# A change to a kernel

A Trainium2 kernel in raw Bass. Each change is traced through the code before it is run; then its result is given, and at the end why.

## The inputs

From the reference program:

~~~python
D_MODEL = 2048
BATCH = 1
SEQ = 256
DEPTH = 1
GRID_W = 64
CTX_LEN = 256
HEAD_DIM = 128
N_Q_HEADS = 16
N_KV_HEADS = 4
Q_PER_KV = N_Q_HEADS // N_KV_HEADS
ATTN_WIDTH = N_Q_HEADS * HEAD_DIM
KV_WIDTH = N_KV_HEADS * HEAD_DIM
N_FOURIER_GROUPS = 4
FOURIER_GROUP_DIM = 256
FOURIER_WIDTH = N_FOURIER_GROUPS * FOURIER_GROUP_DIM
N_BRANCHES = 2
Q_END = ATTN_WIDTH
K_END = Q_END + KV_WIDTH
V_END = K_END + KV_WIDTH
F_END = V_END + FOURIER_WIDTH
IN_WIDTH = F_END + N_BRANCHES * D_MODEL
D_FF = 4 * D_MODEL
N_MOD = 6
Q_BLOCK = 128
ROPE_THETA = 10000.0
ROPE_AXIS_PAIRS = HEAD_DIM // 4
EPS = 1e-6
kernel_name = 'hybrid_gqa_fnet_adaln_prefix_block'
_drawn_inputs = setup_inputs
def setup_inputs(seed: int = 0) -> dict:
    key = jax.random.key(seed)
    ks = jax.random.split(key, 17)
    def nrm(k, shape, scale):
        return jax.random.normal(k, shape, dtype=jnp.float32) * scale
    return {
        'x': nrm(ks[0], (BATCH, SEQ, D_MODEL), 1.0),
        'c': nrm(ks[1], (BATCH, D_MODEL), 1.0),
        'ctx': nrm(ks[2], (BATCH, CTX_LEN, D_MODEL), 1.0),
        'c_ctx': nrm(ks[3], (D_MODEL,), 1.0),
        'w_ada': nrm(ks[4], (DEPTH, D_MODEL, N_MOD * D_MODEL), 0.5 * D_MODEL ** -0.5),
        'b_ada': nrm(ks[5], (DEPTH, N_MOD * D_MODEL), 0.02),
        'norm1_g': 1.0 + nrm(ks[6], (DEPTH, D_MODEL), 0.02),
        'w_in': nrm(ks[7], (DEPTH, D_MODEL, IN_WIDTH), D_MODEL ** -0.5),
        'q_norm_g': 1.0 + nrm(ks[8], (DEPTH, HEAD_DIM), 0.02),
        'k_norm_g': 1.0 + nrm(ks[9], (DEPTH, HEAD_DIM), 0.02),
        'w_attn_o': nrm(ks[10], (DEPTH, ATTN_WIDTH, D_MODEL), ATTN_WIDTH ** -0.5),
        'w_fourier': nrm(ks[11], (DEPTH, FOURIER_WIDTH, D_MODEL), FOURIER_WIDTH ** -0.5),
        'w_out': nrm(ks[12], (DEPTH, D_MODEL, D_MODEL), D_MODEL ** -0.5),
        'norm2_g': 1.0 + nrm(ks[13], (DEPTH, D_MODEL), 0.02),
        'w1': nrm(ks[14], (DEPTH, D_MODEL, D_FF), D_MODEL ** -0.5),
        'w2': nrm(ks[15], (DEPTH, D_FF, D_MODEL), D_FF ** -0.5),
        'final_norm_g': 1.0 + nrm(ks[16], (D_MODEL,), 0.02),
    }
def setup_inputs(seed=0):
    import zlib
    import numpy as np
    out = dict(_drawn_inputs(seed))
    spreads = {}
    factors = {'ctx': 6.324,
     'norm1_g': 8.0,
     'q_norm_g': 8.0,
     'k_norm_g': 8.0,
     'norm2_g': 5.904,
     'final_norm_g': 2.914}
    for name, (base, spread) in spreads.items():
        noise = np.random.default_rng([zlib.crc32(name.encode()), seed]).standard_normal(out[name].shape)
        drawn = base * np.exp(spread * noise) if base else spread * noise
        out[name] = jnp.asarray(drawn.astype(out[name].dtype))
    for name, factor in factors.items():
        out[name] = (out[name] * factor).astype(out[name].dtype)
    return out
~~~

## The kernel

This version passes the check below. Parts that the changes do not touch are left out, as marked.

~~~python
from contextlib import ExitStack
import numpy as np
import concourse.bass as bass
from concourse import mybir
F32 = mybir.dt.float32
F32R = mybir.dt.float32r
ALU = mybir.AluOpType
ACT = mybir.ActivationFunctionType
AX = mybir.AxisListType
P = 128
D = 2048
T = 256
TB = T // P
KT = D // P
HD = 128
NH = 16
NKV = 4
QPK = NH // NKV
DFF = 4 * D
FW = 1024
FG = 256
NC = 1024
HC = 512
EPS = 1e-6
SCALE = HD ** -0.5
K0, V0, FO0, GA0, GF0 = 2048, 2560, 3072, 4096, 6144
RAW = 8
SPL = 4
AHEAD = 2
CHUNKS = [("K", 8), ("V", 8), ("F", 16), ("Q0", 16), ("Q1", 16), ("GA0", 16), ("GA1", 16),
          ("GF0", 16), ("GF1", 16), ("A0", 16), ("B0", 8), ("A1", 16), ("B1", 8), ("O0", 16), ("O1", 16)]
CI = {name: i for i, (name, _) in enumerate(CHUNKS)}
MODS = ["S0", "C0", "S1", "C1"]
MOD_BANKS = {"S0": (0, 1), "C0": (2, 3), "S1": (4, 7), "C1": (4, 7)}
K_AMONG = {("S1", 9): 1, ("S1", 15): 1}
TILES, _k = [], 0
for _name in MODS:
    for _n in range(KT):
        TILES.append((_name, _n))
        for _ in range(K_AMONG.get((_name, _n), 0)):
            TILES.append(("K", _k))
            _k += 1
MODS_END = len(TILES)
for _name, _n in CHUNKS:
    TILES += [(_name, k) for k in range(_k if _name == "K" else 0, _n)]
LAST = {name: m for m, (name, _) in enumerate(TILES)}
FIRST = {name: TILES.index((name, 0)) for name in LAST}
M1 = len(TILES)
N1 = DFF // NC
M2 = M1 + N1 * KT
N2 = DFF // P * (D // NC)
CI1 = len(CHUNKS)
ADA_COLS = [6, 7, 8, 9, 4, 5, 10, 11]
STREAM = []
ADA_AT = {}
ADA_END = {}
_units, _n = 0.0, 0
for _m, (_name, _k) in enumerate(TILES):
    STREAM.append(("M", _m, 0))
    _units += 0.0 if _m < MODS_END else 2.0 if _name in "KV" else 1.0
    ADA_AT[_m] = []
    while _n < 128 and _n < _units * 0.6:
        ADA_AT[_m].append(_n)
        STREAM.append(("A", _n // KT, _n % KT))
        if _n % KT == KT - 1:
            ADA_END[_m] = _n // KT
        _n += 1
assert _n == 128
S1 = len(STREAM)
STREAM_AT = {("M", m): i for i, (kind, m, _) in enumerate(STREAM) if kind == "M"}
SQX = {8 + 2 * n: n for n in range(4)}
XN = {16 + n: n for n in range(4)}
TAB_K = 21
MOD_COLS = {LAST[name] + (2 if p < 3 else 1): p for p, name in enumerate(MODS)}
XTR = {22 + 2 * n: (("x", "c")[n % 2], n // 2) for n in range(16)}
FOUR1 = {FIRST["Q0"] + 1 + d: d for d in range(8)}
FOUR2 = {FIRST["Q0"] + 9 + g: g for g in range(4)}
KTR = {FIRST["V"] + 6 + t: t for t in range(4)}
ROPE_Q = {FIRST[f"Q{c}"] + 17 + g: (c, g) for c in range(2) for g in range(4)}
QTR = {FIRST[f"Q{c}"] + 19 + g: (c, g) for c in range(2) for g in range(4)}
UNITS = NH * TB
SLOT0 = FIRST["Q1"] + 8
SLOTS = {SLOT0 + 2 * u: u for u in range(UNITS + 3)}
OH = {SLOT0 + 2 * UNITS + 1 + g: g for g in range(4)}
OL = {SLOT0 + 2 * (UNITS + 2) + g: g for g in range(4)}
MTR = {FIRST["B0"] + 10 + g: (0, g) for g in range(4)} | {FIRST["O0"] + 1 + g: (1, g) for g in range(4)}
XS_NOW = 3
G1_LOAD, G2_LOAD, X_LOAD = FIRST["Q0"] + 24, FIRST["A0"] + 4, FIRST["A1"] + 20
ADA_SUM = {m + 1: jc for m, jc in ADA_END.items()}
ADA_SUM = {min(m, M1 - 1): jc for m, jc in ADA_SUM.items()}
MISC = [("vec", 0)]
for _m in range(M1):
    if _m in MOD_COLS:
        MISC.append(("mod", MOD_COLS[_m]))
    if _m in XTR:
        MISC.append(XTR[_m])
    if _m in ADA_SUM:
        MISC += [("ada", ADA_SUM[_m], h) for h in range(1 if ADA_SUM[_m] < 4 else 2)]
    if _m in KTR:
        MISC.append(("k", KTR[_m]))
    if _m in FOUR1:
        MISC.append(("four1", FOUR1[_m]))
    if _m in FOUR2:
        MISC.append(("four2", FOUR2[_m]))
    if _m in QTR:
        MISC.append(("q", QTR[_m]))
    if _m in MTR:
        MISC.append(("m", MTR[_m]))
MISC += [("xs", g) for g in range(8)]
MISC_AT, _uses = {}, {4: 0, 5: 0, 6: 0, 7: 0}
_busy_from = next(i for i, k in enumerate(MISC) if k == ("q", (0, 3))) + 1
_busy_to = next(i for i, k in enumerate(MISC) if k == ("m", (0, 0)))
_turn = 0
for _i, _key in enumerate(MISC):
    if _key[0] in ("vec", "mod", "x", "c"):
        _b = (5, 6)[_i % 2]
    elif _busy_from <= _i < _busy_to:
        _b = 5
    else:
        _b = (5, 6, 7)[_turn % 3]
        _turn += 1
    MISC_AT[_key] = (_b, _uses[_b])
    _uses[_b] += 1
HI = [("f", g) for g in range(4)] + [("o", g) for g in range(4)]
HI += [("m", k) for k in MTR.values()] + [("xs", k) for k in range(KT)]
HI_AT = {key: i + 1 for i, key in enumerate(HI)}
def block_program(nc, x, c, ctx_, c_ctx, w_ada, b_ada, norm1_g, w_in, q_norm_g, k_norm_g,
                  w_attn_o, w_fourier, w_out, norm2_g, w1, w2, final_norm_g,
                  identity, dft, rope_c, rope_s, out):
    with ExitStack() as stack:
        base = (nc.sbuf_base + 63) // 64 * 64
        where = {}
        at = base
        for region, size in [("raw", RAW * NC * 4 // 1024), ("wh", 16), ("wl", 16), ("acc", 8), ("h", 32), ("x", 16), ("c", 32),
                             ("q", 16), ("kv", 16), ("f", 16), ("p", 8), ("g1", 8)]:
            where[region] = at
            at += size * 1024
        small = [at]
        def place(name, shape, dt, region, skip=0):
            return nc.alloc_sbuf_tensor_at(name, shape, dt, offset=where[region] + skip)
        def little(name, shape, dt=F32):
            t = nc.alloc_sbuf_tensor_at(name, shape, dt, offset=small[0])
            n = 4
            for d in shape[1:]:
                n *= d
            small[0] += (n + 31) // 32 * 32
            return t
        raw = place("raw", [P, RAW, NC], F32, "raw")
        wh = place("wh", [P, SPL, NC], F32R, "wh")
        wl = place("wl", [P, SPL, NC], F32R, "wl")
        acc = place("acc", [P, 2, NC], F32, "acc")
# ... lines 152 to 231 left out
        bank = [stack.enter_context(nc.psum_tensor(f"bank{i}", [P, HC], F32)) for i in range(8)]
        def sem(name):
            return stack.enter_context(nc.semaphore(name))
# ... lines 235 to 296 left out
        def misc_wait_full(eng, key):
            b, n = MISC_AT[key]
            eng.wait_ge(misc_full[b], n + 1)
            return bank[b]
        def misc_wait_freed(eng, key):
            b, n = MISC_AT[key]
            eng.wait_ge(misc_free[b], n + 1)
        def wait_bank(eng, ci, last, b):
            if b < 3:
                eng.wait_ge(bank_full, 3 * ci + b + 1)
            else:
                eng.wait_ge(gemm_done, last + 1)
        @block.sync
        def _(sp):
            def slot_free(s):
                if s < RAW:
                    return
                kind, a, k = STREAM[s - RAW]
                if kind == "M":
                    sp.wait_ge(wl_done, a + 1)
                else:
                    sp.wait_ge(mac_step, a * KT + k + 1)
            def tile_source(m):
                name, k = TILES[m]
                r = slice(k * P, (k + 1) * P)
                if name in MODS:
                    chunk = "SC".index(name[0]) * 2 + int(name[1])
                    return w_ada[r, chunk * NC:(chunk + 1) * NC]
                if name in "KV":
                    col = K0 if name == "K" else V0
                    return w_in[2 * k * P:2 * (k + 1) * P, col:col + HC].rearrange("(t p) n -> p t n", p=P)
                col0 = {"F": FO0, "Q0": 0, "Q1": NC, "GA0": GA0, "GA1": GA0 + NC, "GF0": GF0, "GF1": GF0 + NC}
# ... lines 329 to 332 left out
            for s, (kind, a, k) in enumerate(STREAM):
                if kind == "M" and a == G1_LOAD:
                    b, n = MISC_AT["four2", 3]
                    sp.wait_ge(misc_full[b], n + 1)
                    sp.dma_start(g1row[:], b_ada[2 * D:3 * D].partition_broadcast(P)).then_inc(g1_in, 16)
                if kind == "M" and a == G2_LOAD:
                    sp.wait_ge(pv_done, UNITS)
                    sp.dma_start(g2row[:], b_ada[5 * D:6 * D].partition_broadcast(P)).then_inc(g2_in, 16)
                if kind == "M" and a == X_LOAD:
                    sp.wait_ge(gemm_done, LAST["A1"] + 1)
                    sp.dma_start(x1[:], x.rearrange("(b p) n -> p b n", p=P)).then_inc(xr_in, 16)
                slot_free(s)
                if kind == "M":
                    src = tile_source(a)
                else:
                    src = w_ada[k * P:(k + 1) * P, ADA_COLS[a] * NC:(ADA_COLS[a] + 1) * NC]
                dst = raw[:, s % RAW, :]
                if kind == "M" and TILES[a][0] in "KV":
                    dst = dst.rearrange("p (t n) -> p t n", t=2)
                sp.dma_start(dst, src).then_inc(raw_full[s % RAW], 16)
            def load_w1(i, k):
                s = S1 + k
                if isinstance(i, int) and i == 0 and k < RAW:
                    slot_free(s)
                else:
                    sp.wait_ge(wl_done, i * KT + (M1 + k - RAW + 1))
                sp.dma_start(raw[:, s % RAW, :], w1[k * P:(k + 1) * P, bass.ts(i, NC)])\
                    .then_inc(raw_full[s % RAW], 16)
# ... lines 361 to 365 left out
            with nc.sync.Fori(0, N2 // 8) as g:
                for j in range(8):
                    sp.wait_ge(wl_done, g * 8 + (M2 + j - RAW + 1))
                    sp.dma_start(raw[:, (S1 + j) % RAW, :],
                                 w2[bass.ds(g * 512 + (j // 2) * P, P), (j % 2) * NC:(j % 2 + 1) * NC])\
                        .then_inc(raw_full[(S1 + j) % RAW], 16)
            sp.wait_ge(x1_ready, 8)
            sp.dma_start(fgrow[:], final_norm_g.partition_broadcast(P)).then_inc(fg_in, 16)
# ... lines 374 to 384 left out
            def then(ins):
                steps[0] += 1
                ins.then_inc(pool_step, 1)
                pool.wait_ge(pool_step, steps[0])
            def rstd(result, total, mean, width, n):
                then(nc.gpsimd.tensor_scalar(mean, total, 1.0 / width, EPS, ALU.mult, ALU.add))
                return nc.gpsimd.tensor_tensor(result, mean, half_neg[:, 0:n], ALU.pow)
# ... lines 392 to 409 left out
        def _(act):
# ... lines 411 to 434 left out
            def split_hi(m_wait, slot_wait, s, m, n_raw):
                act.wait_ge(raw_full[s % RAW], n_raw)
                if slot_wait is not None:
                    act.wait_ge(gemm_done, slot_wait)
                nc.scalar.activation(wh[:, m % SPL, :], raw[:, s % RAW, :], ACT.Copy).then_inc(wh_done, 1)
            def modulate_hi(k):
                act.wait_ge(gain_ready, 1 if k < 4 else 2)
                for src, dst, vv in ((xhT, hT, 0), (chT, cT, 1)):
                    misc_wait_freed(act, (("x", "c")[vv], k))
                    for f in (2 * k, 2 * k + 1):
                        nc.scalar.activation(dst[0][:, f, :], src[:, f, :], ACT.Identity,
                                             bias=mods[:, 0, f, vv:vv + 1], scale=gain1[:, f, vv:vv + 1])\
                            .then_inc(h_hi, 1)
            def evacuate(name, func, dest, **kw):
                for b in range(4):
                    wait_bank(act, CI[name], LAST[name], b)
                    nc.scalar.activation(dest(b), bank[b][:], func, **kw).then_inc(bank_free, 1)
            def cut(t, col):
                return lambda b: t[:, b % 2, col + b // 2 * HC:col + (b // 2 + 1) * HC]
            def squares(src, junk, total, seen, n):
                for h in range(4):
                    if n + h:
                        act.wait_ge(seen, n + h)
                    nc.scalar.activation(junk(h), src(h), ACT.Square, accum_out=total(h)).then_inc(seen, 1)
            def post(m):
                name, k = TILES[m]
                if m in SQX:
                    n = SQX[m]
# ... lines 463 to 466 left out
                    nc.scalar.activation(junk_x[:], t[:, n % 2, :], ACT.Square, accum_out=ssx[:, n:n + 1])\
                        .then_inc(sqx_ready, 1)
                if name in MODS and k == KT - 1:
                    p = MODS.index(name)
                    act.wait_ge(gemm_done, m + 1)
                    if p:
# ... lines 473 to 518 left out
                    if 0 <= g < 4:
                        if g == 0:
                            act.wait_ge(bank_free, 4 * CI[f"Q{ch}"] + 4)
                            if ch == 0:
                                act.wait_ge(sqk_ready, 16)
                        squares(lambda h: qraw[:, g // 2, (g % 2 * 4 + h) * HD:(g % 2 * 4 + h + 1) * HD],
                                lambda h: qrot[:, g // 2, (g % 2 * 4 + h) * HD:(g % 2 * 4 + h + 1) * HD],
                                lambda h: ssq[:, ch, 4 * g + h:4 * g + h + 1], sqq_ready, 16 * ch + 4 * g)
                if m in QTR:
                    ch, g = QTR[m]
                    b = misc_wait_full(act, ("q", (ch, g)))
                    h0 = 8 * ch + g % 2 * 4
                    nc.scalar.activation(qT[:, h0:h0 + 4, g // 2 * P:(g // 2 + 1) * P],
                                         b[:].rearrange("p (h t) -> p h t", h=4), ACT.Copy)\
                        .then_inc(misc_free[MISC_AT["q", (ch, g)][0]], 1)
                if m in SLOTS:
                    u = SLOTS[m]
                    if u < UNITS:
                        h, t = divmod(u, TB)
                        col = 8 * t + h % 8
                        act.wait_ge(nb_ready, u + 1)
                        if u >= 2:
                            act.wait_ge(pt_full, u - 1)
                        nc.scalar.activation(probs[:, u % 2, :], bank[4][:], ACT.Exp, bias=nb[:, u:u + 1],
                                             scale=qs[:, h // 8, col:col + 1], accum_out=rsum[:, u:u + 1])\
                            .then_inc(exp_done, 1)
                    if 2 <= u < UNITS + 2:
                        w = u - 2
                        act.wait_ge(pt_full, w + 1)
                        if w >= 2:
                            act.wait_ge(pv_done, w - 1)
                        nc.scalar.activation(probsT[:, w % 2, :, :].rearrange("p k q -> p (k q)"), bank[6][:], ACT.Copy)\
                            .then_inc(pt_ready, 1)
                    if 3 <= u:
                        w = u - 3
                        h, t = divmod(w, TB)
                        act.wait_ge(pv_done, w + 1)
                        nc.scalar.activation(oT[:, h, t * P:(t + 1) * P], bank[7][:, 0:P], ACT.Copy)\
                            .then_inc(o_ready, 1)
                for ch in range(2):
                    if m == LAST[f"GA{ch}"]:
                        if ch == 0:
                            misc_wait_full(act, ("q", (1, 3)))
                        evacuate(f"GA{ch}", ACT.Tanh, cut(gateA, ch * NC), scale=0.5)
                    if m == LAST[f"GF{ch}"]:
                        evacuate(f"GF{ch}", ACT.Tanh, cut(gateF, ch * NC), scale=0.5)
                if m in OH:
                    g = OH[m]
                    act.wait_ge(s_done, UNITS)
                    act.wait_ge(o_ready, 8 * (g + 1))
                    nc.scalar.activation(oS[0][:, 4 * g:4 * g + 4, :], oT[:, 4 * g:4 * g + 4, :], ACT.Copy)\
                        .then_inc(hi_done, 1)
                if m in MTR:
                    ch, g = MTR[m]
                    b = misc_wait_full(act, ("m", (ch, g)))
                    f = 8 * ch + 2 * g
                    nc.scalar.activation(mT[0][:, f:f + 2, :].rearrange("p f t -> p (f t)"), b[:], ACT.Copy, scale=0.5)\
                        .then_inc(hi_done, 1)
                for ch in range(2):
                    if m == LAST[f"O{ch}"]:
                        for b in range(4):
                            n = 4 * ch + b
                            act.wait_ge(x1_ready, n + 1)
                            if n:
                                act.wait_ge(sq1_ready, n)
                            nc.scalar.activation(junk_1[:, b, :], cut(x1, ch * NC)(b), ACT.Square,
                                                 accum_out=ss1[:, b % 2, 2 * ch + b // 2:2 * ch + b // 2 + 1])\
                                .then_inc(sq1_ready, 1)
            def modulate2_hi(g):
                b = misc_wait_full(act, ("xs", g))
                for j in range(2):
                    f = 2 * g + j
                    nc.scalar.activation(h2T[0][:, f, :], b[:, j * T:(j + 1) * T], ACT.Identity,
                                         bias=mods2[:, 0, f:f + 1], scale=gain2[:, f:f + 1]).then_inc(hi_done, 1)
            for m, (name, k) in enumerate(TILES):
                if name == "K":
                    modulate_hi(k)
                s = STREAM_AT["M", m]
                split_hi(m, m - SPL + 1 if m >= SPL else None, s, m, 16 * (s // RAW + 1))
                if m >= AHEAD:
                    post(m - AHEAD)
            def hi_1(i, k):
                s = S1 + k
                split_hi(None, i * KT + (M1 + k - SPL + 1), s, k, i * (16 * KT // RAW) + 16 * (s // RAW + 1))
            def hidden(i, g):
                act.wait_ge(hT_full, i * 4 + (g + 1))
                nc.scalar.activation(hid[:, bass.ds(i * 8 + 2 * g, 2), :], bank[4 + g][:].rearrange("p (f t) -> p f t", f=2),
                                     ACT.Square).then_inc(hid_ready, 1)
            for k in range(KT):
                hi_1(0, k)
                if k < AHEAD:
                    post(M1 - AHEAD + k)
                if k == AHEAD - 1:
                    for g in range(XS_NOW):
                        modulate2_hi(g)
                if AHEAD <= k and XS_NOW + k - AHEAD < 8:
                    modulate2_hi(XS_NOW + k - AHEAD)
            with nc.scalar.Fori(1, N1) as i:
                for k in range(KT):
                    hi_1(i, k)
                    if 3 <= k < 7:
                        hidden(i - 1, k - 3)
            def hi_2(g, j):
                s = S1 + j
                if j % 4 == 0:
                    q = j // 4
                    if not (isinstance(g, int) and g == 0):
                        act.wait_ge(gemm_done, g * 8 + (M2 + j - 4))
                    nc.scalar.activation(hidS[0][:, q, :, :], hid[:, bass.ds(g * 4 + 2 * q, 2), :], ACT.Copy)\
                        .then_inc(hs_hi, 1)
                split_hi(None, g * 8 + (M2 + j - SPL + 1), s, j,
                         g * (16 * 8 // RAW) + 16 * ((s + (M2 - M1)) // RAW + 1))
            for j in range(8):
                hi_2(0, j)
                if j == 1:
                    for g in range(4):
                        hidden(N1 - 1, g)
            with nc.scalar.Fori(1, N2 // 8) as g:
                for j in range(8):
                    hi_2(g, j)
            for b in range(8):
                n, half, t = b // 4, b // 2 % 2, b % 2
                act.wait_ge(x2_ready, b + 1)
                if b:
                    act.wait_ge(sq2_ready, b)
                nc.scalar.activation(junk_2[:, b, :], x1[:, t, n * NC + half * HC:n * NC + (half + 1) * HC], ACT.Square,
                                     accum_out=ss2[:, t, 2 * n + half:2 * n + half + 1]).then_inc(sq2_ready, 1)
        @block.vector
        def _(dve):
            steps = [0]
            def then(ins):
                steps[0] += 1
                ins.then_inc(dve_step, 1)
                dve.wait_ge(dve_step, steps[0])
            dve.wait_ge(tanh_ready, 1)
            then(nc.vector.tensor_scalar(th[:], th[:], 1.0, 0.5, ALU.add, ALU.mult))
            nc.vector.tensor_tensor(cc[:].rearrange("p k v -> p v k"), th[:],
                                    cols[:, 0:2 * KT].rearrange("p (v k) -> p v k", v=2), ALU.mult).then_inc(cc_ready, 1)
            dve.wait_ge(cc4_hi, 1)
            cc4_k = cc4[:, 0:4 * KT].rearrange("p (k v) -> p k v", v=4)
            nc.vector.tensor_tensor(cc4_k[:, :, 2:4], cc[:], cc4_k[:, :, 0:2].bitcast(F32), ALU.subtract)\
                .then_inc(cc4_ready, 1)
            def rope_tables(which):
                pair = gq[:, which, :].rearrange("p (j two) -> p j two", two=2)
                for t in range(TB):
                    then(nc.vector.tensor_tensor(tabC[:, t, :], ropeC[:, t, :], gq[:, which, :], ALU.mult))
                    s_in = ropeS[:, t, :].rearrange("p (j two) -> p j two", two=2)
                    s_out = tabS[:, t, :].rearrange("p (j two) -> p j two", two=2)
                    for e in range(2):
                        then(nc.vector.tensor_tensor(s_out[:, :, e], s_in[:, :, e], pair[:, :, 1 - e], ALU.mult))
            def mod_columns(p):
                half, kind = divmod(p, 2)
                b = misc_wait_full(dve, ("mod", p))
                f = slice(8 * half, 8 * half + 8)
                bias = cols[:, 64 + 16 * kind + 8 * half:72 + 16 * kind + 8 * half]
                mine = b[:, 0:16].rearrange("p (f v) -> p f v", v=2)
                for vv in range(2):
                    ins = nc.vector.tensor_tensor(mods[:, kind, f, vv], mine[:, :, vv], bias, ALU.add)
                    if vv == 0:
                        then(ins)
                ins.then_inc(misc_free[MISC_AT["mod", p][0]], 1)
                if kind == 1:
                    misc_wait_freed(dve, ("mod", p))
                    for vv in range(2):
                        g = cols[:, 32 + 8 * half:40 + 8 * half]
                        ins = nc.vector.scalar_tensor_tensor(gain1[:, f, vv], mods[:, 1, f, vv], 1.0, g, ALU.add, ALU.mult)
                        if vv == 0:
                            then(ins)
                    ins.then_inc(gain_ready, 1)
            def modulate_lo(k):
                for vv, (src, dst) in enumerate(((xhT, hT), (chT, cT))):
                    n = 2 * k + vv
                    misc_wait_freed(dve, (("x", "c")[vv], k))
                    dve.wait_ge(gain_ready, 1 if k < 4 else 2)
                    if n >= 2:
                        dve.wait_ge(h_lo, n - 1)
                    for j in range(2):
                        f = 2 * k + j
                        nc.vector.tensor_scalar(hmod[:, vv, j, :], src[:, f, :], gain1[:, f, vv:vv + 1],
                                                mods[:, 0, f, vv:vv + 1], ALU.mult, ALU.add).then_inc(h_tmp, 1)
                    dve.wait_ge(h_tmp, 2 * n + 2)
                    dve.wait_ge(h_hi, 2 * n + 2)
                    nc.vector.tensor_tensor(dst[1][:, 2 * k:2 * k + 2, :], hmod[:, vv, :, :],
                                            dst[0][:, 2 * k:2 * k + 2, :].bitcast(F32), ALU.subtract).then_inc(h_lo, 1)
            def split_lo(n_wh, s, m):
                dve.wait_ge(wh_done, n_wh)
                nc.vector.tensor_tensor(wl[:, m % SPL, :], raw[:, s % RAW, :], wh[:, m % SPL, :].bitcast(F32), ALU.subtract)\
                    .then_inc(wl_done, 1)
            def mac(j):
                jc, k = divmod(j, KT)
                s = STREAM.index(("A", jc, k))
                dve.wait_ge(raw_full[s % RAW], 16 * (s // RAW + 1))
                if k == 0:
                    if jc == 0:
                        dve.wait_ge(gemm_done, MODS_END)
                        misc_wait_full(dve, ("mod", 3))
                    if jc >= 2:
                        misc_wait_full(dve, ("ada", jc - 2, 0 if jc < 6 else 1))
                    nc.vector.tensor_scalar(acc[:, jc % 2, :], raw[:, s % RAW, :], cc[:, k, 0:1], None, ALU.mult)\
                        .then_inc(mac_step, 1)
                else:
                    dve.wait_ge(mac_step, j)
                    nc.vector.scalar_tensor_tensor(acc[:, jc % 2, :], raw[:, s % RAW, :], cc[:, k, 0:1], acc[:, jc % 2, :],
                                                   ALU.mult, ALU.add).then_inc(mac_step, 1)
            def rotate(src, dst, t, n):
                c_b = tabC[:, t, :].unsqueeze(1).to_broadcast([P, n, HD])
                s_b = tabS[:, t, :].rearrange("p (j two) -> p j two", two=2)
                s4 = src.rearrange("p (h j two) -> p h j two", h=n, two=2)
                d4 = dst.rearrange("p (h j two) -> p h j two", h=n, two=2)
                for e in range(2):
                    then(nc.vector.tensor_tensor(d4[:, :, :, e], s4[:, :, :, 1 - e],
                                                 s_b[:, :, e].unsqueeze(1).to_broadcast([P, n, HD // 2]), ALU.mult))
                s3 = src.rearrange("p (h d) -> p h d", h=n)
                then(nc.vector.tensor_tensor(s3, s3, c_b, ALU.mult))
                return nc.vector.tensor_tensor(dst, dst, src, ALU.add)
            def cut(t, col):
                return lambda b: t[:, b % 2, col + b // 2 * HC:col + (b // 2 + 1) * HC]
            def post(m):
# ... lines 737 to 742 left out
                if m == TAB_K:
                    dve.wait_ge(rope_in, 64)
                    rope_tables(1)
                if m in MOD_COLS and MOD_COLS[m] < 3:
                    mod_columns(MOD_COLS[m])
                if m in ADA_SUM:
                    jc = ADA_SUM[m]
                    if jc < 4:
# ... lines 751 to 756 left out
                        if kind == 1:
                            misc_wait_freed(dve, ("ada", jc, 0))
                            nc.vector.scalar_tensor_tensor(gain2[:, f], mods2[:, 1, f], 1.0,
                                                           cols[:, 48 + 8 * half:56 + 8 * half], ALU.add, ALU.mult)\
                                .then_inc(g_done, 1)
                    else:
                        row, arrived = ((g1row, g1_in), (g2row, g2_in))[(jc - 4) // 2]
                        dve.wait_ge(arrived, 16)
# ... lines 765 to 770 left out
                if 0 <= t < 4:
# ... lines 772 to 775 left out
                    if t < TB:
                        then(rotate(src, dst, t, NKV))
                    else:
                        then(nc.vector.tensor_tensor(d3, s3, gq[:, 1, :].unsqueeze(1).to_broadcast([P, NKV, HD]), ALU.mult))
                    if t == 3:
# ... lines 781 to 801 left out
                if m in SLOTS:
                    u = SLOTS[m]
                    if u < UNITS:
                        h, t = divmod(u, TB)
                        col = 8 * t + h % 8
                        dve.wait_ge(s_done, u + 1)
                        then(nc.vector.tensor_reduce(mx[:, u:u + 1], bank[4][:], AX.X, ALU.max))
                        dve.wait_ge(rstd_ready, 3 + h // 8)
                        nc.vector.tensor_tensor(nb[:, u:u + 1], mx[:, u:u + 1], nqs[:, h // 8, col:col + 1], ALU.mult)\
                            .then_inc(nb_ready, 1)
                    if 1 <= u < UNITS + 1:
                        w = u - 1
                        dve.wait_ge(exp_done, w + 1)
                        then(nc.vector.reciprocal(rinv[:, w:w + 1], rsum[:, w:w + 1]))
                        nc.vector.tensor_scalar(probs[:, w % 2, :], probs[:, w % 2, :], rinv[:, w:w + 1], None, ALU.mult)\
                            .then_inc(pn_ready, 1)
                if m in OL:
                    g = OL[m]
                    dve.wait_ge(pv_done, UNITS)
                    dve.wait_ge(hi_done, HI_AT["o", g])
                    nc.vector.tensor_tensor(oS[1][:, 4 * g:4 * g + 4, :], oT[:, 4 * g:4 * g + 4, :],
                                            oS[0][:, 4 * g:4 * g + 4, :].bitcast(F32), ALU.subtract).then_inc(ol_done, 1)
                for ch in range(2):
                    if m == LAST[f"A{ch}"]:
                        dve.wait_ge(bank_free, 4 * CI["GF1"] + 4)
                        for b in range(4):
                            wait_bank(dve, CI[f"A{ch}"], m, b)
                            part = cut(gateA, ch * NC)(b)
                            nc.vector.scalar_tensor_tensor(part, part, 1.0, bank[b][:], ALU.add, ALU.mult)\
                                .then_inc(bank_free, 1)
                    if m == LAST[f"B{ch}"]:
                        for b in range(4):
                            wait_bank(dve, CI[f"B{ch}"], m, b)
                            part = cut(gateF, ch * NC)(b)
                            nc.vector.scalar_tensor_tensor(part, part, 1.0, bank[b][:], ALU.add, ALU.mult)\
                                .then_inc(bank_free, 1)
                        for b in range(4):
                            dve.wait_ge(bank_free, 4 * CI[f"B{ch}"] + b + 1)
                            part = cut(gateA, ch * NC)(b)
                            nc.vector.tensor_tensor(part, part, cut(gateF, ch * NC)(b), ALU.add).then_inc(mid_done, 1)
                    if m == LAST[f"O{ch}"]:
                        dve.wait_ge(xr_in, 16)
                        for b in range(4):
                            n = 4 * ch + b
                            wait_bank(dve, CI[f"O{ch}"], m, b)
                            col = ch * NC + b // 2 * HC
                            if ch:
                                dve.wait_ge(x1_ready, b + 1)
                            nc.vector.tensor_tensor(scr[:, b, :], bank[b][:], g1row[:, col:col + HC], ALU.mult)\
                                .then_inc(bank_free, 1)
                            dve.wait_ge(bank_free, 4 * CI[f"O{ch}"] + b + 1)
                            part = cut(x1, ch * NC)(b)
                            nc.vector.tensor_tensor(part, part, scr[:, b, :], ALU.add).then_inc(x1_ready, 1)
                if m in MTR:
                    ch, g = MTR[m]
                    b = misc_wait_full(dve, ("m", (ch, g)))
                    dve.wait_ge(hi_done, HI_AT["m", (ch, g)])
                    f = 8 * ch + 2 * g
                    nc.vector.scalar_tensor_tensor(mT[1][:, f:f + 2, :].rearrange("p f t -> p (f t)"), b[:], 0.5,
                                                   mT[0][:, f:f + 2, :].rearrange("p f t -> p (f t)").bitcast(F32),
                                                   ALU.mult, ALU.subtract)\
                        .then_inc(misc_free[MISC_AT["m", (ch, g)][0]], 1)
            def modulate2_lo(g):
                b = misc_wait_full(dve, ("xs", g))
                dve.wait_ge(hi_done, HI_AT["xs", 2 * g + 1])
                if g >= 2:
                    misc_wait_freed(dve, ("xs", g - 2))
                for j in range(2):
                    f = 2 * g + j
                    then(nc.vector.tensor_scalar(hmod2[:, g % 2, j, :], b[:, j * T:(j + 1) * T], gain2[:, f:f + 1],
                                                 mods2[:, 0, f:f + 1], ALU.mult, ALU.add))
                nc.vector.tensor_tensor(h2T[1][:, 2 * g:2 * g + 2, :], hmod2[:, g % 2, :, :],
                                        h2T[0][:, 2 * g:2 * g + 2, :].bitcast(F32), ALU.subtract)\
                    .then_inc(misc_free[MISC_AT["xs", g][0]], 1)
            for m, (name, k) in enumerate(TILES):
                if name == "K":
                    if k == 4:
                        mod_columns(3)
                    modulate_lo(k)
                split_lo(m + 1, STREAM_AT["M", m], m)
                for j in ADA_AT[m]:
                    mac(j)
                if m >= AHEAD:
                    post(m - AHEAD)
            def lo_1(i, k):
                split_lo(i * KT + (M1 + k + 1), S1 + k, k)
            def relu(i):
                for b in range(4):
                    if b < 3:
                        dve.wait_ge(bank_full, i * 3 + (3 * CI1 + b + 1))
                    else:
                        dve.wait_ge(gemm_done, i * KT + (M1 + KT))
                    if b == 0:
                        if not (isinstance(i, int) and i == 0):
                            dve.wait_ge(hT_full, i * 4)
                    nc.vector.tensor_scalar(hs[:, b % 2, b // 2 * HC:(b // 2 + 1) * HC], bank[b][:], 0.0, None, ALU.max)\
                        .then_inc(bank_free, 1)
            for k in range(KT):
                lo_1(0, k)
                if k < AHEAD:
                    post(M1 - AHEAD + k)
                if k == AHEAD - 1:
                    dve.wait_ge(rstd_ready, 5)
                    for half in range(2):
                        for t in range(TB):
                            nc.vector.tensor_scalar(xs[:, t, half * NC:(half + 1) * NC], x1[:, t, half * NC:(half + 1) * NC],
                                                    rs1[:, t:t + 1], None, ALU.mult).then_inc(xs_ready, 1)
                    dve.wait_ge(g_done, 2)
                    for g in range(XS_NOW):
                        modulate2_lo(g)
                if AHEAD <= k and XS_NOW + k - AHEAD < 8:
                    modulate2_lo(XS_NOW + k - AHEAD)
            with nc.vector.Fori(1, N1) as i:
                for k in range(KT):
                    lo_1(i, k)
                    if k == 1:
                        relu(i - 1)
            def lo_2(g, j):
                if j % 4 == 0:
                    q = j // 4
                    dve.wait_ge(hs_hi, g * 2 + (q + 1))
                    nc.vector.tensor_tensor(hidS[1][:, q, :, :], hid[:, bass.ds(g * 4 + 2 * q, 2), :],
                                            hidS[0][:, q, :, :].bitcast(F32), ALU.subtract).then_inc(hs_lo, 1)
                split_lo(g * 8 + (M2 + j + 1), S1 + j, j)
            for j in range(8):
                lo_2(0, j)
                if j == 1:
                    relu(N1 - 1)
            with nc.vector.Fori(1, N2 // 8) as g:
                for j in range(8):
                    lo_2(g, j)
            for b in range(8):
                n, half, t = b // 4, b // 2 % 2, b % 2
                if b % 4 < 3:
                    dve.wait_ge(bank_full, 3 * (CI1 + N1) + 3 * n + b % 4 + 1)
                else:
                    dve.wait_ge(gemm_done, M2 + N2 - 1 + n)
                col = n * NC + half * HC
                then(nc.vector.tensor_tensor(scr2[:, b, :], bank[b][:], g2row[:, col:col + HC], ALU.mult))
                nc.vector.tensor_tensor(x1[:, t, col:col + HC], x1[:, t, col:col + HC], scr2[:, b, :], ALU.add)\
                    .then_inc(x2_ready, 1)
            dve.wait_ge(rstd_ready, 6)
            dve.wait_ge(fg_in, 16)
            for t in range(TB):
                nc.vector.scalar_tensor_tensor(res[:, t, :], x1[:, t, :], rs2[:, t:t + 1], fgrow[:], ALU.mult, ALU.mult)\
                    .then_inc(res_ready, 1)
        @block.tensor
        def _(pe):
            def misc_take(key):
                b, n = MISC_AT[key]
                if n:
                    pe.wait_ge(misc_free[b], n)
                return bank[b], misc_full[b]
            def products(b, terms, start, stop):
                for j, (a_hi, a_lo, w_hi, w_lo) in enumerate(terms):
                    first, last = start and j == 0, stop and j == len(terms) - 1
                    nc.tensor.matmul(bank[b][:], a_hi, w_hi, start=first, stop=False)
                    nc.tensor.matmul(bank[b][:], a_hi, w_lo, start=False, stop=False)
                    ins = nc.tensor.matmul(bank[b][:], a_lo, w_hi, start=False, stop=last)
                return ins
            def tile_products(a, k, slot, banks, start, stop, free=None):
                for n, b in enumerate(banks):
                    half, t = n // 2, n % 2
                    if free is not None:
                        pe.wait_ge(bank_free, free + n)
                    w = slice(half * HC, (half + 1) * HC)
                    cols_t = slice(t * P, (t + 1) * P)
                    ins = products(b, [(a[0][:, k, cols_t], a[1][:, k, cols_t], wh[:, slot, w], wl[:, slot, w])], start, stop)
                    if n == 3:
                        ins.then_inc(gemm_done, 1)
                    elif stop:
                        ins.then_inc(bank_full, 1)
# ... lines 974 to 979 left out
            def token_transposes(key, src, f0):
                b, full = misc_take(key)
                for n in range(4):
                    f, t = f0 + n // 2, n % 2
                    ins = nc.tensor.transpose(b[:, n * P:(n + 1) * P], src[:, t, f * P:(f + 1) * P], ident[:])
                ins.then_inc(full, 1)
            def hook(m):
# ... lines 987 to 998 left out
                if m in ADA_SUM:
                    jc = ADA_SUM[m]
                    pe.wait_ge(mac_step, KT * (jc + 1))
                    if jc < 4:
# ... lines 1003 to 1006 left out
                        ins.then_inc(full, 1)
                    else:
                        for half in range(2):
                            b, full = misc_take(("ada", jc, half))
# ... lines 1011 to 1028 left out
                if m in FOUR2:
# ... lines 1030 to 1034 left out
                    for o in range(2):
                        for e in range(2):
                            for part, tab in ((0, 0), (1, 2 * FG)):
                                ins = nc.tensor.matmul(b[:, o * T:(o + 1) * T], dft_sb[:, e, tab + o * P:tab + (o + 1) * P],
                                                       ab[:, 2 * g + e, part * T:(part + 1) * T],
                                                       start=(e == 0 and part == 0), stop=(e == 1 and part == 1))
                    ins.then_inc(full, 1)
                if m in QTR:
# ... lines 1043 to 1050 left out
                if m in SLOTS:
                    u = SLOTS[m]
                    if u == 0:
# ... lines 1054 to 1056 left out
                        for bb in (6, 7):
                            pe.wait_ge(misc_free[bb], max(n + 1 for key, (x_, n) in MISC_AT.items()
                                                          if x_ == bb and MISC.index(key) < _busy_from))
                    if u < UNITS:
                        h, t = divmod(u, TB)
                        if h % 8 == 0 and t == 0:
                            for g in range(4):
                                misc_wait_freed(pe, ("q", (h // 8, g)))
# ... lines 1065 to 1087 left out
                if m in MTR:
                    ch, g = MTR[m]
                    if ch == 0 and g == 0:
                        pe.wait_ge(o_ready, UNITS)
                    pe.wait_ge(mid_done, 4 * (ch + 1))
                    token_transposes(("m", (ch, g)), gateA, 8 * ch + 2 * g)
            for m, (name, k) in enumerate(TILES):
                last = m == LAST[name]
                if name == "K":
                    pe.wait_ge(h_lo, 2 * (k + 1))
                pe.wait_ge(wl_done, m + 1)
                if name in MODS:
                    if name == "C1" and k == 0:
                        pe.wait_ge(modrow_ready, 6)
                    for half in range(2):
                        for part in (wh, wl):
                            ins = nc.tensor.matmul(bank[MOD_BANKS[name][half]][:], cc4[:, 4 * k:4 * k + P],
                                                   part[:, m % SPL, half * HC:(half + 1) * HC],
                                                   start=(k == 0 and part is wh), stop=(k == KT - 1 and part is wl))
                    ins.then_inc(gemm_done, 1)
                elif name in "KV":
                    for t in range(4):
                        if k == 0:
                            if name == "K":
                                pe.wait_ge(modrow_ready, 4)
                            else:
                                pe.wait_ge(bank_free, 4 * CI["K"] + t + 1)
                        a = hT if t < TB else cT
                        cols_t = slice(t % 2 * P, (t % 2 + 1) * P)
                        ins = products(t, [(a[0][:, 2 * k + j, cols_t], a[1][:, 2 * k + j, cols_t],
# ... lines 1118 to 1121 left out
                        elif last:
                            ins.then_inc(bank_full, 1)
                else:
                    a = {"A": oS, "B": yT, "O": mT}.get(name[0], hT)
                    if name[0] == "A" and k % 4 == 0:
                        pe.wait_ge(ol_done, k // 4 + 1)
                    if name == "B0" and k == 0:
                        for g in range(4):
                            misc_wait_freed(pe, ("four2", g))
                    if name[0] == "O" and k % 2 == 0 and name == "O0":
                        misc_wait_freed(pe, ("m", divmod(k // 2, 4)))
                    tile_products(a, k, m % SPL, range(4), k == 0, last, 4 * CI[name] - 3 if k == 0 else None)
                hook(m)
            def xs_transposes(g):
                pe.wait_ge(xs_ready, 2 if g < 4 else 4)
                token_transposes(("xs", g), xs, 2 * g)
            for g in range(XS_NOW):
                xs_transposes(g)
            def first_product(i, k):
                pe.wait_ge(wl_done, i * KT + (M1 + k + 1))
                if isinstance(i, int) and i == 0 and k % 2 == 0:
                    misc_wait_freed(pe, ("xs", k // 2))
                tile_products(h2T, k, k % SPL, range(4), k == 0, k == KT - 1,
                              i * 4 + (4 * CI1 - 3) if k == 0 else None)
            def hidden_transposes(i, g):
                if g == 0:
                    pe.wait_ge(bank_free, i * 4 + 4 * (CI1 + 1))
                if isinstance(i, int) and i == 0:
                    if g in (1, 2, 3):
                        pe.wait_ge(misc_free[4 + g], _uses[4 + g])
                else:
                    pe.wait_ge(hid_ready, i * 4 + (g - 3))
                for n in range(4):
                    f, t = 2 * g + n // 2, n % 2
                    ins = nc.tensor.transpose(bank[4 + g][:, n * P:(n + 1) * P], hs[:, t, f * P:(f + 1) * P], ident[:])
                ins.then_inc(hT_full, 1)
# ... lines 1158 to 1172 left out
            def second_product(g, j, start, stop):
                if j % 4 == 0:
                    pe.wait_ge(hs_lo, g * 2 + (j // 4 + 1))
                pe.wait_ge(wl_done, g * 8 + (M2 + j + 1))
                n = j % 2
                if start and j == 0:
                    pe.wait_ge(bank_free, 4 * (CI1 + N1))
                if start and j == 1:
                    pe.wait_ge(hid_ready, 4 * N1)
                q, e = divmod(j // 2, 2)
                tile_products([hidS[0][:, q, :, :], hidS[1][:, q, :, :]], e, j % SPL, range(4 * n, 4 * n + 4),
                              start and j < 2, stop and j >= 6)
            for j in range(8):
                second_product(0, j, True, False)
# ... lines 1187 to 1208 left out
INPUTS = ["x", "c", "ctx", "c_ctx", "w_ada", "b_ada", "norm1_g", "w_in", "q_norm_g", "k_norm_g", "w_attn_o",
          "w_fourier", "w_out", "norm2_g", "w1", "w2", "final_norm_g"]
def kernel(**inputs):
# ... lines 1212 to 1215 left out
    for name in INPUTS:
        a = np.ascontiguousarray(inputs[name])
        if a.shape[0] == 1 and a.ndim > 1:
            a = a[0]
        arrays[f"in_{name}"] = a
    arrays |= {f"in_{name}": a for name, a in constants().items()}
    for name, a in arrays.items():
        args.append(nc.dram_tensor(name, a.shape, mybir.dt.from_np(a.dtype), kind="ExternalInput").ap())
    out = nc.dram_tensor("out_0", (T, D), F32, kind="ExternalOutput").ap()
# ... lines 1225 to 1228 left out
~~~

## The check

Each version is built for the chip and then run in the instruction-level simulator with its race detector on. The run must end, and the outputs must be finite and agree with the reference within bounds. A version can fail by a data race, a semaphore race, a deadlock, NaN or inf, wrong values, a read of memory that it has not written, or a refusal by the build. The simulator fills memory that was never written with NaN and refuses most reads of bytes that still belong to an earlier tile.

## Change 1, to the kernel above

~~~diff
--- before.py
+++ after.py
@@ -32,7 +32,7 @@
 CI = {name: i for i, (name, _) in enumerate(CHUNKS)}
 MODS = ["S0", "C0", "S1", "C1"]
 MOD_BANKS = {"S0": (0, 1), "C0": (2, 3), "S1": (4, 7), "C1": (4, 7)}
-K_AMONG = {("S1", 9): 1, ("S1", 15): 1}
+K_AMONG = {("S1", 6): 1, ("S1", 15): 1, ("C1", 11): 1}
 TILES, _k = [], 0
 for _name in MODS:
     for _n in range(KT):
@@ -57,9 +57,9 @@
 _units, _n = 0.0, 0
 for _m, (_name, _k) in enumerate(TILES):
     STREAM.append(("M", _m, 0))
-    _units += 0.0 if _m < MODS_END else 2.0 if _name in "KV" else 1.0
+    _units += 0.0 if _m < MODS_END + 2 else 2.0 if _name in "KV" else 1.0
     ADA_AT[_m] = []
-    while _n < 128 and _n < _units * 0.6:
+    while _n < 128 and _n < _units * 0.62:
         ADA_AT[_m].append(_n)
         STREAM.append(("A", _n // KT, _n % KT))
         if _n % KT == KT - 1:
@@ -73,6 +73,7 @@
 TAB_K = 21
 MOD_COLS = {LAST[name] + (2 if p < 3 else 1): p for p, name in enumerate(MODS)}
 XTR = {22 + 2 * n: (("x", "c")[n % 2], n // 2) for n in range(16)}
+MODULATE = {TILES.index(("K", k)) - (2 if k < 4 else 0 if k == 4 else 1): k for k in range(8)}
 FOUR1 = {FIRST["Q0"] + 1 + d: d for d in range(8)}
 FOUR2 = {FIRST["Q0"] + 9 + g: g for g in range(4)}
 KTR = {FIRST["V"] + 6 + t: t for t in range(4)}
@@ -591,8 +592,8 @@
                     nc.scalar.activation(h2T[0][:, f, :], b[:, j * T:(j + 1) * T], ACT.Identity,
                                          bias=mods2[:, 0, f:f + 1], scale=gain2[:, f:f + 1]).then_inc(hi_done, 1)
             for m, (name, k) in enumerate(TILES):
-                if name == "K":
-                    modulate_hi(k)
+                if m in MODULATE:
+                    modulate_hi(MODULATE[m])
                 s = STREAM_AT["M", m]
                 split_hi(m, m - SPL + 1 if m >= SPL else None, s, m, 16 * (s // RAW + 1))
                 if m >= AHEAD:
@@ -874,10 +875,10 @@
                                         h2T[0][:, 2 * g:2 * g + 2, :].bitcast(F32), ALU.subtract)\
                     .then_inc(misc_free[MISC_AT["xs", g][0]], 1)
             for m, (name, k) in enumerate(TILES):
-                if name == "K":
-                    if k == 4:
+                if m in MODULATE:
+                    if MODULATE[m] == 4:
                         mod_columns(3)
-                    modulate_lo(k)
+                    modulate_lo(MODULATE[m])
                 split_lo(m + 1, STREAM_AT["M", m], m)
                 for j in ADA_AT[m]:
                     mac(j)
~~~

### Trace

1. The diff, hunk by hunk.
 - `K_AMONG` goes from two early K tiles to three: after S1 tile 6, S1 tile 15 and C1 tile 11. Tile numbers, `MODS_END`, `LAST["C1"]` and `MOD_COLS` follow from it.
 - `_units` starts at `MODS_END + 2` and the factor becomes 0.62. This touches `STREAM`, `ADA_AT`, `ADA_END` and the raw slots.
 - A new dict `MODULATE` maps a tile index to a K index.
 - The scalar queue calls `modulate_hi(MODULATE[m])` (hT[0], cT[0], `h_hi`, wait on `gain_ready`).
 - The vector queue calls `modulate_lo(MODULATE[m])`, and `mod_columns(3)` when the value is 4 (hmod, hT[1], cT[1], `h_tmp`, `h_lo`, `gain_ready`).

2. The tile numbers. S0 is 0..15, C0 is 16..31, S1 0..6 is 32..38, K0 is 39, S1 7..15 is 40..48, K1 is 49, C1 0..11 is 50..61, K2 is 62, and C1 12..15 is 63..66. `MODS_END` = 67. The chunk loop starts K at `_k` = 3: K3 = 67, K4 = 68, K5 = 69, K6 = 70, K7 = 71. V starts at 72. In the passing version `MODS_END` is 66 and K2..K7 are 66..71, so V onward keeps its numbers. `LAST["C1"]` moves from 65 to 66, and `MOD_COLS` becomes {17:0, 33:1, 50:2, 67:3}.

3. Does `assert _n == 128` still hold? Units count from tile 69: three K tiles give 6, eight V tiles 16, and the remaining chunks 192, in total 214. 214 * 0.62 = 132.68, above 128, so the stream reaches 128 before the end. The assert closes this. The steps per tile are at most two, so no tile ends two `jc` groups.

4. Does `MISC` reorder? Mod 3 is now appended at 67 instead of 66. The last `XTR` entry is at 52, the first `KTR` at 78, and the first ada sum needs 16 macs that begin at 69. Nothing lies between, so the order and the banks in `MISC_AT` are unchanged.

5. `MODULATE` by hand, with `TILES.index(("K", k)) - (2 if k < 4 else 0 if k == 4 else 1)`.
 - k=0: 39-2 = 37. k=1: 49-2 = 47. k=2: 62-2 = 60. k=3: 67-2 = 65.
 - k=4: 68-0 = 68. k=5: 69-1 = 68. k=6: 70-1 = 69. k=7: 71-1 = 70.
 
 Keys 4 and 5 are both 68. A dict comprehension keeps the later value, so `MODULATE` = {37:0, 47:1, 60:2, 65:3, 68:5, 69:6, 70:7}. The value 4 is absent.

6. Are the early entries sound? At m=37 the scalar queue waits for `gain_ready` 1 and the freed banks of ("x",0) and ("c",0), transposed at tiles 22 and 24. `mod_columns(1)` runs in the vector queue's `post(33)`, at its m=35, before m=37. For k=3 at 65, ("c",3) is transposed at tile 36. `dve.wait_ge(h_hi, 2 * n + 2)` reaches at most 16 for k=3, which four `modulate_hi` calls supply. K0 reads at tile 39 behind `pe.wait_ge(h_lo, 2 * (k + 1))`. These entries close.

7. Who now calls `mod_columns(3)`? The vector `post` excludes it: `if m in MOD_COLS and MOD_COLS[m] < 3:`. The only other call is `if MODULATE[m] == 4: mod_columns(3)`, and by step 5 that test is never true. So `mod_columns(3)` is never issued.

8. What depends on it? The printed increment `ins.then_inc(gain_ready, 1)` sits under `if kind == 1`, hence p=1 and p=3 only. With p=3 gone, `gain_ready` ends at 1. At m=68 the scalar queue enters `modulate_hi(5)`, whose first line is `act.wait_ge(gain_ready, 1 if k < 4 else 2)`, a wait for 2. It sits before `split_hi` for tile 68, so `wh_done` stops at 68 and nothing later on that queue issues.

9. The vector queue at m=68 enters `modulate_lo(5)` and stops at `dve.wait_ge(gain_ready, 1 if k < 4 else 2)`, also waiting for 2. `wl_done` stays at 68 and `h_lo` at 8. The tensor queue at tile 68 (K4) needs `h_lo` 10, then `wl_done` 69; neither arrives. The load queue then stalls in `slot_free`, which needs `wl_done` or `mac_step`. No engine can move.

10. Would a different surviving value at 68 have helped the scalar queue? C1's row is evacuated in scalar `post(66)`, which runs at m=68 after the modulate call and after `split_hi`. The printed part waits for `gemm_done` 67 there. A modulate call with k at least 4 at the top of m=68 precedes that evacuation, which presumably feeds the mod 3 transposes in `hook`. Part of `post` and of `hook` is left out, so that second cycle is not settled; step 8 does not need it.

11. Could another fault come first? Up to m=67 the copies, subtracts and tile products keep their printed waits, and `modulate_lo` still separates reuse of `hmod` by `h_lo`. The first mac is at tile 69 on the vector queue, behind the block. Skipped K4 data in hT would matter only if tile 68 ran, and it cannot.

12. Weighing. The key collision at 68 drops the only call of `mod_columns(3)`, and two queues then wait for a `gain_ready` of 2 that no printed line can supply. This is certain on every schedule and comes before any output. The forecast is a run that stops in tile 68 with engines waiting for ever.

Verdict before the run: it deadlocks (chance of passing: 2 in 100).

### Result

The version deadlocked.

~~~text
DeadlockException: Deadlock detected!
simulate(): machine quiescent with 5 timeline(s) still parked — deadlock:
  The program has branches, so an instruction said to be still to come may never run.
  Core 0: ACT is stuck at I-1554 (EventSemaphore, just before kernel.py:446): gain_ready (Sem130) is 1 and must be >= 2. Everything found on this core that adds to it has run; DVE I-3179 (TensorScalarPtr, kernel.py:685) is the last in program order.
  Core 0: DVE is stuck at I-3312 (EventSemaphore, just before kernel.py:698): gain_ready (Sem130) is 1 and must be >= 2. Everything found on this core that adds to it has run; DVE I-3179 (TensorScalarPtr, kernel.py:685) is the last in program order.
  Core 0: PL is stuck at I-1207 (EventSemaphore, just before kernel.py:391): sqk_ready (Sem147) is 0 and must be >= 16. ACT I-1610 (Activation, kernel.py:459) would add 1, but comes 38 instructions after I-1554, where ACT is stuck; 15 more instructions would add to it.
  Core 0: SP is stuck at I-286 (DMACopy, kernel.py:353): wl_done (Sem135) is 68 and must be >= 69. DVE I-3327 (TensorTensor, kernel.py:706) would add 1, but comes 10 instructions after I-3312, where DVE is stuck; 251 more instructions would add to it.
  Core 0: PE is stuck at I-5607 (EventSemaphore, just before kernel.py:993): modrow_ready (Sem126) is 6 and must be >= 8. ACT I-1565 (Activation, kernel.py:476) would add 1, but comes 8 instructions after I-1554, where ACT is stuck; 1 more instruction would add to it.
~~~

## Trying a fix

Step 5's collision at 68 and step 7's lost `mod_columns(3)` leave ACT and DVE at `gain_ready` 1, needing 2. Step 10 matters too: PE's `modrow_ready` 6 awaits ACT's `post(66)`. Starting K4 at 69, then one K index per tile, supplies both.

~~~diff
--- before.py
+++ after.py
@@ -74,5 +74,5 @@
 MOD_COLS = {LAST[name] + (2 if p < 3 else 1): p for p, name in enumerate(MODS)}
 XTR = {22 + 2 * n: (("x", "c")[n % 2], n // 2) for n in range(16)}
-MODULATE = {TILES.index(("K", k)) - (2 if k < 4 else 0 if k == 4 else 1): k for k in range(8)}
+MODULATE = {TILES.index(("K", k)) - (2 if k < 4 else -1): k for k in range(8)}
 FOUR1 = {FIRST["Q0"] + 1 + d: d for d in range(8)}
 FOUR2 = {FIRST["Q0"] + 9 + g: g for g in range(4)}
~~~

The keys become 37, 47, 60, 65, 69, 70, 71, 72, all distinct. ACT finishes `post(66)` before 69, so PE can fill mod 3 and DVE can raise `gain_ready` to 2. K7 at tile 71 receives `h_lo` 16 from iteration 72; ACT's preceding `split_hi` for 71 needs only `gemm_done` 68. No wait cycle appears. The remaining risk is a fault from the moved stream or early tiles in left-out code, which seems modest. Chance of passing: 87 in 100.

The patched version passed the check.

The run confirms that K4 at 69, with one K index per iteration, completes and gives values within bounds; no chip ran it. The patch cures both the lost key and the wait that preceded `post(66)`, which no run tested apart. It keeps three early K tiles and the new stream. It gives up the planned one-iteration lead of K5 to K7: K4 to K7 are now modulated one iteration after their own tile's.

## Why change 1 failed

Two rules bear on the case, and the first decides the run. A wait needs an increment that is issued somewhere. On a queue that runs in order, the work that leads to that increment must also come before the wait.

Before the change, the loops called `modulate_hi(k)` and `modulate_lo(k)` directly at each K tile, so no item could be lost, and `mod_columns(3)` came at K4 itself. C1 ended at 65, so ACT's `post(65)` ran in iteration 67, ahead of the first wait for the second gain. With three early K tiles that evacuation runs in iteration 68, behind the modulate call at its top. Keeping K4 at 68 would thus likely have closed a circle: DVE on PE's mod 3 result, PE on ACT's evacuation, ACT on the gain from DVE. That placement was not run.

A chip would hang too; the Trainium skill's page "Debugging Trainium Hangs" lists unsatisfiable semaphore waits as a cause.

The trace in hindsight. The forecast was right. Step 5 decided it, with steps 7 and 8. Step 9 reads the waits of tile 68 rightly but is false in placing the tensor queue's stop there: PE is stuck on `modrow_ready`, which fits the mod 3 work of `hook(67)`, before tile 68. Its `wl_done` of 68 matches the message.

Step 4 is false in "the order and the banks in `MISC_AT` are unchanged". The new start and factor of `_units` move the first ada sum from tile 79 to tile 83, so the `KTR` entries at 79 to 81 now come before it in `MISC`, and banks change. The deadlock does not rest on this, and the patched version passed with the new order.

Step 10 rested on left-out lines and left the second cycle open. The PE line supports it, since the missing ACT increment comes behind ACT's stuck wait. The patched version avoids it: C1 still ends at 66, but its evacuation in iteration 68 now precedes the first modulate call for K4, in iteration 69.

To carry over. When per-tile work is rescheduled through a dict keyed by a computed tile index, check that no two items share a key and that every item with a side effect survives. Then check that each moved wait still follows any work on its own queue that leads to its increment.
